# Two-layer trunk: feed-forward, sparse attention, retention and cross-attention over 512 tokens

A Trainium2 kernel in Tile, and a series of changes to it. Each change is traced through the code, then its result is given.

The kernel keeps the residual stream feature-major in eight `x` tiles of 128 by 512 and runs, for each of two layers, `ffn`, `mixer`, `xattn` and a second `ffn`. `unit` loads a weight chunk by DMA and splits it into a high and a low F32R part, and `mm3` forms a product from three matmuls that accumulate in PSUM. ScalarE does copies, squares and the Exp and Tanh activations, VectorE does arithmetic and the Newton steps of the reciprocal square root, and GpSimd adds from SBUF. Working tiles come from pools in which all tiles of one tag share a fixed number of slots, and PSUM is divided into four `mm` and four `s` banks. The framework orders every access and slot reuse by the recorded reads and writes of each tile, and the last `ffn` works in two token halves through `down_halves`.

## The inputs

The reference program's inputs, by name, type and shape:

~~~text
x: float32 [1, 512, 1024]
mem: float32 [1, 256, 1024]
ffn1_pre_g: float32 [2, 1024]
ffn1_w_gate: float32 [2, 1024, 2816]
ffn1_w_up: float32 [2, 1024, 2816]
ffn1_w_down: float32 [2, 2816, 1024]
ffn1_post_g: float32 [2, 1024]
mix_pre_g: float32 [2, 1024]
w_in: float32 [2, 1024, 3352]
cmp_pe: float32 [2, 2, 32, 64]
cmp_w1: float32 [2, 2, 2048, 256]
cmp_w2: float32 [2, 2, 256, 64]
nsa_out_g: float32 [2, 512]
ret_gn_g: float32 [2, 512]
w_out: float32 [2, 1024, 1024]
mix_post_g: float32 [2, 1024]
xa_pre_g: float32 [2, 1024]
xa_mem_g: float32 [2, 1024]
xa_wq: float32 [2, 1024, 1024]
xa_wk: float32 [2, 1024, 1024]
xa_wv: float32 [2, 1024, 1024]
xa_wo: float32 [2, 1024, 1024]
xa_post_g: float32 [2, 1024]
ffn2_pre_g: float32 [2, 1024]
ffn2_w_gate: float32 [2, 1024, 2816]
ffn2_w_up: float32 [2, 1024, 2816]
ffn2_w_down: float32 [2, 2816, 1024]
ffn2_post_g: float32 [2, 1024]
~~~

## The kernel

This version passes the check below.

~~~python
from contextlib import ExitStack
import numpy as np
import concourse.bass as bass
import concourse.tile as tile
from concourse import mybir
from concourse._compat import with_exitstack
F32 = mybir.dt.float32
F32R = mybir.dt.float32r
I32 = mybir.dt.int32
AF = mybir.ActivationFunctionType
ALU = mybir.AluOpType
AX = mybir.AxisListType
PSUM = bass.MemoryType.PSUM
P = 128
T = 512
NT = T // P
D = 1024
NC = D // P
DEPTH = 2
FF = 2816
NF = FF // P
GROUPS = ((0, 8), (8, 15), (15, 22))
HALVES = (slice(0, T // 2), slice(T // 2, T))
MEM = 256
EPS = 1e-6
NEG = -1e30
H = 8
DH = 64
NCMP = 31
RH = 4
G_F1PRE, G_F1POST, G_MIXPRE, G_MIXPOST, G_XAPRE, G_XAMEM, G_XAPOST, G_F2PRE, G_F2POST = (8 * i for i in range(9))
G_NSA, G_RET, G_W2, G_PE = 72, 76, 80, 336
NSMALL = 400
C_ID, C_ALIBI, C_VALID, C_QS = 0, 128, 640, 641
NCONST = 645
FF_UNITS = {"ffn1": ("ffn1_gu", "ffn1_dn"), "ffn2": ("ffn2_gu", "ffn2_dn")}
@with_exitstack
def trunk(ctx: ExitStack, tc: tile.TileContext, a: dict, out: bass.AP):
    nc = tc.nc
    pe, act, dve, pool = nc.tensor, nc.scalar, nc.vector, nc.gpsimd
    cp = ctx.enter_context(tc.tile_pool(name="const", bufs=1))
    wp = ctx.enter_context(tc.tile_pool(name="wts", bufs=4))
    bp = ctx.enter_context(tc.tile_pool(name="work", bufs=1))
    sp = ctx.enter_context(tc.tile_pool(name="small", bufs=12))
    pp = ctx.enter_context(tc.tile_pool(name="psum", bufs=1, space=PSUM))
    slots = {"b": 24, "xs": 16, "h": 16, "kv": 6}
    def big(name, dt=F32, shape=(P, T), tag="b"):
        return bp.tile(list(shape), dt, name=name, tag=tag, bufs=slots[tag])
    def acc(name):
        return pp.tile([P, T], F32, name=name, tag="mm", bufs=4)
    def aux(name):
        return pp.tile([P, T], F32, name=name, tag="s", bufs=4)
    def tiny(name, n, dt=F32):
        return sp.tile([P, n], dt, name=name, tag="t%d" % n, bufs=4 if n > 8 else 16)
    small = [cp.tile([P, NSMALL], F32, name=f"small{l}") for l in range(DEPTH)]
    x = [cp.tile([P, T], F32, name=f"x{c}") for c in range(NC)]
    cst = cp.tile([P, NCONST], F32, name="cst")
    ident = cst[:, C_ID : C_ID + P]
    alibi = cst[:, C_ALIBI : C_ALIBI + T]
    valid = cst[:, C_VALID : C_VALID + 1]
    def unit(src, n):
        raw = wp.tile([P, 1024], F32, name="raw", tag="raw", bufs=3)[:, :n]
        nc.sync.dma_start(raw, src)
        hi = wp.tile([P, 1024], F32R, name="whi", tag="whi", bufs=4)[:, :n]
        lo = wp.tile([P, 1024], F32R, name="wlo", tag="wlo", bufs=4)[:, :n]
        act.activation(hi, raw, AF.Copy)
        dve.tensor_tensor(lo, raw, hi.bitcast(F32), op=ALU.subtract)
        return hi, lo
    def raw_unit(src, n):
        raw = wp.tile([P, 1024], F32, name="raw", tag="raw", bufs=3)[:, :n]
        nc.sync.dma_start(raw, src)
        return raw
    nc.sync.dma_start(small[0], a["small"][0])
    nc.sync.dma_start(x[0], a["xT"][0])
    first = {0: unit(a["ffn1_gu"][0, 0, 0], 1024)}
    for c in range(1, 4):
        nc.sync.dma_start(x[c], a["xT"][c])
    first[1] = unit(a["ffn1_gu"][0, 0, 1], 1024)
    for c in range(4, NC):
        nc.sync.dma_start(x[c], a["xT"][c])
    nc.sync.dma_start(cst, a["consts"])
    nc.sync.dma_start(small[1], a["small"][1])
    half1, half2 = [], []
    for l in range(DEPTH):
        s = small[l]
        for g, lst in ((G_F1POST, half1), (G_F2POST, half2)):
            hg = cp.tile([P, NC], F32, name=f"hg{l}_{g}")
            dve.tensor_scalar(hg, s[:, g : g + NC], 0.5, None, op0=ALU.mult)
            lst.append(hg)
    def mm3(ps, ah, al, bh, bl, start, stop):
        pe.matmul(ps, ah, bh, start=start, stop=False)
        pe.matmul(ps, ah, bl, start=False, stop=False)
        pe.matmul(ps, al, bh, start=False, stop=stop)
    def split(src, name, gain=None, tag="b"):
        hi = big(name + "h", F32R, tag=tag)
        lo = big(name + "l", F32R, tag=tag)
        if gain is None:
            act.activation(hi, src, AF.Copy)
            dve.tensor_tensor(lo, src, hi.bitcast(F32), op=ALU.subtract)
        else:
            act.activation(hi, src, AF.Copy, scale=gain)
            dve.scalar_tensor_tensor(lo, src, gain, hi.bitcast(F32), op0=ALU.mult, op1=ALU.subtract)
        return hi, lo
    def newton(v, n):
        i1 = tiny("rs_i", n, I32)
        dve.tensor_scalar(i1, v.bitcast(I32), 1, None, op0=ALU.logical_shift_right)
        y = tiny("rs_y", n)
        dve.tensor_scalar(y.bitcast(I32), i1, -1.0, 1597463007.0, op0=ALU.mult, op1=ALU.add)
        for _ in range(3):
            t = tiny("rs_t", n)
            dve.tensor_tensor(t, y, y, op=ALU.mult)
            t2 = tiny("rs_u", n)
            dve.scalar_tensor_tensor(t2, t, -0.5, v, op0=ALU.mult, op1=ALU.mult)
            y2 = tiny("rs_y", n)
            dve.scalar_tensor_tensor(y2, t2, 1.5, y, op0=ALU.add, op1=ALU.mult)
            y = y2
        return y
    def sumsq(acc_t, src, c, eng):
        if c == 0:
            n = src.shape[-1]
            acc_t = big("ssq")[:, :n]
            act.activation(acc_t, src, AF.Square)
            return acc_t
        sq = big("sq")[:, : acc_t.shape[-1]]
        act.activation(sq, src, AF.Square)
        eng.tensor_tensor(acc_t, acc_t, sq, op=ALU.add)
        return acc_t
    def rms_cols(ssq, n, width):
        nt = width // P
        ps = aux("rms_ps")
        for j in range(nt):
            pe.transpose(ps[:, j * P : (j + 1) * P], ssq[:, j * P : (j + 1) * P], ident)
        t = tiny("rms_s", nt)
        dve.tensor_reduce(t, ps[:, :width].rearrange("p (j n) -> p j n", n=P), axis=AX.X, op=ALU.add)
        v = tiny("rms_v", nt)
        dve.tensor_scalar(v, t, 1.0 / n, EPS, op0=ALU.mult, op1=ALU.add)
        return newton(v, nt)
    def row_bc(cols, nt):
        ps = aux("bc_ps")
        for j in range(nt):
            pe.transpose(ps[:, j * P : (j + 1) * P], cols[:, j : j + 1].to_broadcast([P, P]), ident)
        return ps[:, : nt * P]
    xs = []
    def split_x(c, gcols, ts_=slice(0, T)):
        if len(xs) == c:
            xs.append((big("xsh", F32R, tag="xs"), big("xsl", F32R, tag="xs")))
        hi, lo = xs[c][0][:, ts_], xs[c][1][:, ts_]
        g = gcols[:, c : c + 1]
        act.activation(hi, x[c][:, ts_], AF.Copy, scale=g)
        dve.scalar_tensor_tensor(lo, x[c][:, ts_], g, hi.bitcast(F32), op0=ALU.mult, op1=ALU.subtract)
    def gcols(l, col):
        return small[l][:, col : col + NC]
    def prenorm():
        xh, xl = [h for h, _ in xs], [lo for _, lo in xs]
        xs.clear()
        ssq, part = None, None
        for c in range(4):
            ssq = sumsq(ssq, x[c], c, pool)
        for c in range(4, NC):
            part = sumsq(part, x[c], c - 4, dve)
        dve.tensor_tensor(ssq, ssq, part, op=ALU.add)
        cols = rms_cols(ssq, D, T)
        ps = row_bc(cols, NT)
        bc = big("rstd_bc")
        act.activation(bc, ps, AF.Copy)
        return xh, xl, cols, bc
    def postnorm(y, ssq, gains, nxt, ts_=slice(0, T)):
        w = ts_.stop - ts_.start
        ps = row_bc(rms_cols(ssq[:, ts_], D, w), w // P)
        for c in range(NC):
            t = big("yn")[:, :w]
            dve.scalar_tensor_tensor(t, y[c][:, ts_], gains[:, c : c + 1], ps, op0=ALU.mult, op1=ALU.mult)
            (dve if c == 0 else pool).tensor_tensor(x[c][:, ts_], x[c][:, ts_], t, op=ALU.add)
            split_x(c, nxt, ts_)
    def out_proj(src, l, oh, ol):
        y, ssq = [], None
        for c in range(NC):
            wh, wl = unit(src[l, c], 1024)
            ps = acc("ps_o")
            for k in range(NC):
                s = slice(k * P, (k + 1) * P)
                mm3(ps, wh[:, s], wl[:, s], oh[k], ol[k], k == 0, k == NC - 1)
            ssq = sumsq(ssq, ps, c, dve if c == NC - 1 else pool)
            yc = big("y")
            dve.tensor_copy(yc, ps)
            y.append(yc)
        return y, ssq
    def out_halves(src, l, oh, ol, gains, nxt):
        y, ssq, w = [], None, {}
        for c in range(NC):
            wh, wl = unit(src[l, c], 1024)
            y.append(big("y"))
            if c >= NC - 2:
                w[c] = wh, wl
                continue
            ps = acc("ps_o")
            for k in range(NC):
                s = slice(k * P, (k + 1) * P)
                mm3(ps, wh[:, s], wl[:, s], oh[k], ol[k], k == 0, k == NC - 1)
            ssq = sumsq(ssq, ps, c, pool)
            dve.tensor_copy(y[c], ps)
        for ts_ in HALVES:
            for c in w:
                ps = acc("ps_o")[:, : T // 2]
                for k in range(NC):
                    s = slice(k * P, (k + 1) * P)
                    mm3(ps, w[c][0][:, s], w[c][1][:, s], oh[k][:, ts_], ol[k][:, ts_], k == 0, k == NC - 1)
                sq = big("sq")[:, : T // 2]
                act.activation(sq, ps, AF.Square)
                dve.tensor_tensor(ssq[:, ts_], ssq[:, ts_], sq, op=ALU.add)
                dve.tensor_copy(y[c][:, ts_], ps)
            postnorm(y, ssq, gains, nxt, ts_)
    def ffn(l, which, gains, nxt, filler=None, prep=None, halves=False):
        gu, dn = FF_UNITS[which]
        if filler:
            filler()
        xh, xl, cols, bc = prenorm()
        y, ssq = [None] * NC, None
        for gi, (f0, f1) in enumerate(GROUPS):
            hh, hl = [], []
            for f in range(f0, f1):
                w = [first.pop(b) if b in first else unit(a[gu][l, f, b], 1024) for b in range(2)]
                pss = [acc("ps_gu") for _ in range(2)]
                for ts_ in HALVES if halves and f == 0 else (slice(0, T),):
                    for (wh, wl), ps in zip(w, pss):
                        for k in range(NC):
                            s = slice(k * P, (k + 1) * P)
                            mm3(ps[:, ts_], wh[:, s], wl[:, s], xh[k][:, ts_], xl[k][:, ts_], k == 0, k == NC - 1)
                g1 = big("g1")
                dve.tensor_tensor(g1, pss[0], bc, op=ALU.mult)
                th = big("th")
                act.activation(th, g1, AF.Tanh, scale=0.5)
                u1 = big("u1")
                dve.tensor_tensor(u1, pss[1], bc, op=ALU.mult)
                dve.scalar_tensor_tensor(g1, th, 1.0, g1, op0=ALU.add, op1=ALU.mult)
                dve.scalar_tensor_tensor(u1, g1, 0.5, u1, op0=ALU.mult, op1=ALU.mult)
                h_, l_ = split(u1, "h", tag="h")
                hh.append(h_)
                hl.append(l_)
            n = f1 - f0
            last = gi == len(GROUPS) - 1
            if prep and last:
                prep()
            if last and nxt is None:
                down_halves(a[dn][l], f0, n, hh, hl, y, gains)
                return
            for c in range(NC):
                wh, wl = unit(a[dn][l, c][:, f0 * P : f1 * P], n * P)
                ps = acc("ps_dn")
                for k in range(n):
                    s = slice(k * P, (k + 1) * P)
                    mm3(ps, wh[:, s], wl[:, s], hh[k], hl[k], k == 0, k == n - 1)
                if gi == 0:
                    y[c] = big("y")
                    act.activation(y[c], ps, AF.Copy)
                else:
                    dve.tensor_tensor(y[c], ps, y[c], op=ALU.add)
                if last:
                    ssq = sumsq(ssq, y[c], c, dve if c == NC - 1 else pool)
        postnorm(y, ssq, gains, nxt)
    def down_halves(src, f0, n, hh, hl, y, gains):
        w = []
        for c in range(NC):
            if c < 4:
                wh, wl = unit(src[c][:, f0 * P : (f0 + n) * P], n * P)
                w.append([(wh[:, k * P : (k + 1) * P], wl[:, k * P : (k + 1) * P]) for k in range(n)])
            else:
                raw = raw_unit(src[c][:, f0 * P : (f0 + n) * P], n * P)
                parts = []
                for k0 in (0, 4):
                    m = min(4, n - k0) * P
                    h_, l_ = big("dh", F32R, tag="xs")[:, :m], big("dl", F32R, tag="xs")[:, :m]
                    act.activation(h_, raw[:, k0 * P : k0 * P + m], AF.Copy)
                    dve.tensor_tensor(l_, raw[:, k0 * P : k0 * P + m], h_.bitcast(F32), op=ALU.subtract)
                    parts += [(h_[:, k * P : (k + 1) * P], l_[:, k * P : (k + 1) * P]) for k in range(m // P)]
                w.append(parts)
        for ts_ in HALVES:
            ssq = None
            for c in range(NC):
                ps = acc("ps_dn")[:, : T // 2]
                for k in range(n):
                    mm3(ps, w[c][k][0], w[c][k][1], hh[k][:, ts_], hl[k][:, ts_], k == 0, k == n - 1)
                dve.tensor_tensor(y[c][:, ts_], ps, y[c][:, ts_], op=ALU.add)
                ssq = sumsq(ssq, y[c][:, ts_], c, dve if c == NC - 1 else pool)
            ps = row_bc(rms_cols(ssq, D, T // 2), NT // 2)
            for c in range(NC):
                t = big("yn")[:, : T // 2]
                dve.scalar_tensor_tensor(t, y[c][:, ts_], gains[:, c : c + 1], ps, op0=ALU.mult, op1=ALU.mult)
                (dve if c % 2 == 0 else pool).tensor_tensor(x[c][:, ts_], x[c][:, ts_], t, op=ALU.add)
                nc.sync.dma_start(out[c][:, ts_], x[c][:, ts_])
    mem_rows = {}
    kv = {}
    def mem_norm():
        ssq = None
        for c in range(NC):
            m = bp.tile([P, MEM], F32, name="memc", tag="mc", bufs=3)
            nc.scalar.dma_start(m, a["memT"][c])
            ssq = sumsq(ssq, m, c, pool)
        cols = rms_cols(ssq, D, MEM)
        ps = row_bc(cols, 2)
        bc = cp.tile([P, MEM], F32, name="mem_bc")
        act.activation(bc, ps, AF.Copy)
        keep = cp.tile([P, 2], F32, name="mem_cols")
        dve.tensor_copy(keep, cols)
        mem_rows["bc"], mem_rows["cols"] = bc, keep
    def mem_split(l):
        mh, ml = [], []
        for c in range(NC):
            m = bp.tile([P, MEM], F32, name="memc", tag="mc", bufs=3)
            nc.scalar.dma_start(m, a["memT"][c])
            hl = big("memg", F32R, tag="xs").rearrange("p (s m) -> p s m", s=2)
            g = small[l][:, G_XAMEM + c : G_XAMEM + c + 1]
            act.activation(hl[:, 0], m, AF.Copy, scale=g)
            dve.scalar_tensor_tensor(hl[:, 1], m, g, hl[:, 0].bitcast(F32), op0=ALU.mult, op1=ALU.subtract)
            mh.append(hl[:, 0])
            ml.append(hl[:, 1])
        kv["m", l] = (mh, ml)
    def mem_keys(l, c0, c1):
        mh, ml = kv["m", l]
        for c in range(c0, c1):
            wh, wl = unit(a["wk"][l, c], 1024)
            ps = acc("ps_mk")[:, :MEM]
            for k in range(NC):
                s = slice(k * P, (k + 1) * P)
                mm3(ps, wh[:, s], wl[:, s], mh[k], ml[k], k == 0, k == NC - 1)
            if c % 2 == 0:
                kv["k", l, c // 2] = big("mk", shape=(P, 2, MEM), tag="kv")
            dve.tensor_tensor(kv["k", l, c // 2][:, c % 2], ps, mem_rows["bc"], op=ALU.mult)
    def mem_values(l, half):
        mh, ml = kv["m", l]
        ps = [acc("ps_mv") for _ in range(2)]
        for kg in range(4):
            wh, wl = unit(a["wv"][l, half, kg], 1024)
            for kk in range(2):
                k = kg * 2 + kk
                s = slice(kk * 512, (kk + 1) * 512)
                for m in range(2):
                    ms = slice(m * P, (m + 1) * P)
                    mm3(ps[m], mh[k][:, ms], ml[k][:, ms], wh[:, s], wl[:, s], k == 0, k == NC - 1)
        for m in range(2):
            t = big("mv", tag="kv")
            act.activation(t, ps[m], AF.Copy, scale=mem_rows["cols"][:, m : m + 1])
            kv["v", l, m, half] = t
    def mixer(l, nxt, filler=None, prep=None):
        sm = small[l]
        if filler:
            filler()
        xh, xl, cols, bc = prenorm()
        def fm(j):
            wh, wl = unit(a["win_fm"][l, j], 1024)
            ps = acc("ps_fm")
            for k in range(NC):
                s = slice(k * P, (k + 1) * P)
                mm3(ps, wh[:, s], wl[:, s], xh[k], xl[k], k == 0, k == NC - 1)
            return ps
        def fm_plain(j, name, tag="b"):
            t = big(name, tag=tag)
            dve.tensor_tensor(t, fm(j), bc, op=ALU.mult)
            return t
        def tm(src, n, per):
            ps = [acc("ps_tm") for _ in range(NT)]
            for k0 in range(0, NC, per):
                kn = min(per, NC - k0)
                wh, wl = unit(src[:, k0 * n : (k0 + kn) * n], kn * n)
                for kk in range(kn):
                    k = k0 + kk
                    s = slice(kk * n, (kk + 1) * n)
                    for i in range(NT):
                        ts_ = slice(i * P, (i + 1) * P)
                        mm3(ps[i][:, :n], xh[k][:, ts_], xl[k][:, ts_], wh[:, s], wl[:, s], k == 0, k == NC - 1)
            return ps
        kb = sp.tile([P, 4, 64], F32, name="kb", tag="kb", bufs=1)
        vb = big("vb", shape=(P, 2, 256))
        pool.memset(kb, 0.0)
        pool.memset(vb, 0.0)
        def blocks(v, kc_f):
            f = [big("cf", shape=(P, 8, 2, 32)) for _ in range(2)]
            for hf in range(2):
                pool.memset(f[hf][:, :, :, NCMP:], 0.0)
                for par in range(2):
                    for g in range(2):
                        rows = slice(g * DH, (g + 1) * DH)
                        src = kc_f[rows].rearrange("p (n l b) -> p b l n", l=8, b=2)[:, par]
                        dst = f[hf][par * DH : (par + 1) * DH, :, g, :NCMP]
                        p0 = G_PE + v * 32 + par * 16 + hf * 8
                        dve.tensor_tensor(dst, src[:, :, hf : hf + NCMP],
                                          sm[rows, p0 : p0 + 8].unsqueeze(2).to_broadcast([DH, 8, NCMP]), op=ALU.add)
            return f
        def compress(v, f, ph, u0, u1):
            for u in range(u0, u1):
                w1 = raw_unit(a["cmp_w1"][l, v][:, u * 1024 : (u + 1) * 1024], 1024)
                for q4 in range(4):
                    lp = u * 4 + q4
                    rhs = f[lp // 8][:, lp % 8].rearrange("p g n -> p (g n)")
                    for hc in range(2):
                        pe.matmul(ph[hc], w1[:, q4 * 256 + hc * P : q4 * 256 + (hc + 1) * P], rhs,
                                  start=lp == 0, stop=lp == 15)
        def hidden(ph):
            hid = big("hid")[:, :128].rearrange("p (c g n) -> p c g n", c=2, g=2)
            th = big("hth")[:, :128].rearrange("p (c g n) -> p c g n", c=2, g=2)
            for hc in range(2):
                p3 = ph[hc].rearrange("p (g n) -> p g n", g=2)
                act.activation(th[:, hc], p3, AF.Tanh, scale=0.5)
                dve.scalar_tensor_tensor(hid[:, hc], th[:, hc], 1.0, p3, op0=ALU.add, op1=ALU.mult)
            return hid
        def compressed(v, hid):
            w2 = sm[:, G_W2 + v * P : G_W2 + (v + 1) * P].rearrange("p (c d) -> p c d", c=2)
            if v == 0:
                w2d = big("w2d", shape=(P, 2, 2, 128))[:, :, :, :DH]
                for u in range(2):
                    pool.tensor_copy(w2d[:, :, u], w2)
                w2f = big("w2f")[:, :256]
                pool.tensor_copy(w2f.rearrange("p (c u d) -> p c u d", c=2, u=2), w2d)
                pk = aux("ps_kc")[:, :64]
                for hc in range(2):
                    pe.matmul(pk, w2f[:, hc * P : (hc + 1) * P], hid[:, hc].rearrange("p g n -> p (g n)"),
                              start=hc == 0, stop=hc == 1)
                for c in range(4):
                    g = c // 2
                    for u in range(2):
                        r = slice(u * DH, (u + 1) * DH)
                        dve.tensor_scalar(kb[r, c, u * 32 : u * 32 + 32], pk[r, g * 32 : g * 32 + 32],
                                          0.5 * 2.0 ** -(2 * c + u + 1), None, op0=ALU.mult)
            else:
                for g in range(2):
                    h4 = big("h4")[:, :256].rearrange("p (c r n) -> p c r n", c=2, r=4)
                    for r in range(4):
                        pool.tensor_copy(h4[:, :, r], hid[:, :, g])
                    pv = aux("ps_vc")[:, :DH]
                    for hc in range(2):
                        pe.matmul(pv, h4[:, hc].rearrange("p r n -> p (r n)"), w2[:, hc], start=hc == 0, stop=hc == 1)
                    for r in range(4):
                        rs = slice(r * 32, (r + 1) * 32)
                        dve.tensor_scalar(vb[rs, g, r * DH : (r + 1) * DH], pv[rs], 0.5, None, op0=ALU.mult)
        cf = [blocks(v, fm_plain(6 + v, "kvc")) for v in range(2)]
        q = []
        ph = [aux("ps_hid")[:, :64] for _ in range(2)]
        for c in range(4):
            t = big("q")
            dve.scalar_tensor_tensor(t, fm(c), cst[:, C_QS + c : C_QS + c + 1], bc, op0=ALU.mult, op1=ALU.mult)
            q.append(t)
            compress(0, cf[0], ph, c, c + 1)
        hid_k = hidden(ph)
        ph = [aux("ps_hid")[:, :64] for _ in range(2)]
        ksel = []
        for b in range(2):
            ksel.append(fm_plain(4 + b, "ksel"))
            compress(1, cf[1], ph, 2 * b, 2 * b + 2)
            if b == 0:
                compressed(0, hid_k)
        hid_v = hidden(ph)
        vsel = [big("vsel", shape=(P, 2, 256)) for _ in range(2)]
        gates = sp.tile([P, NT, 24], F32, name="gates", tag="gates", bufs=2)
        for i, ps in enumerate(tm(a["win_vg"][l], 280, 3)):
            act.activation(vsel[i // 2][:, i % 2], ps[:, :256], AF.Copy, scale=cols[:, i : i + 1])
            act.activation(gates[:, i], ps[:, 256:280], AF.Copy, scale=cols[:, i : i + 1])
        compressed(1, hid_v)
        act.activation(gates, gates, AF.Tanh, scale=0.5)
        dve.tensor_scalar(gates, gates, 0.5, 0.5, op0=ALU.mult, op1=ALU.add)
        g0 = gates[:, 0].rearrange("p (h b) -> p h b", b=3)[:, :, 0]
        dve.tensor_scalar(g0, g0, valid, None, op0=ALU.mult)
        o_nsa = bp.tile([P, NT, T], F32, name="onsa", tag="onsa", bufs=1)
        tcm = []
        for u in range(2):
            t = big("tcm", shape=(P, 2, H, 32))
            nc.sync.dma_start(t, a["tcmp"][:, u * 512 : (u + 1) * 512].rearrange("p (i h n) -> p i h n", i=2, h=H))
            tcm += [t[:, 0], t[:, 1]]
        def cmp_attn(i):
            ps = aux("ps_cs")[:, :256]
            for c in range(4):
                pe.matmul(ps[:, c * 64 : (c + 1) * 64], q[c][:, i * P : (i + 1) * P], kb[:, c], start=True, stop=True)
            pc = big("cp")[:, :256]
            s = pc.rearrange("p (h n) -> p h n", h=H)
            dve.tensor_tensor(s, ps.rearrange("p (h n) -> p h n", h=H), tcm[i], op=ALU.add)
            m = tiny("cmx", H)
            dve.tensor_reduce(m, s, axis=AX.X, op=ALU.max)
            dve.tensor_tensor(s, s, m.unsqueeze(2).to_broadcast([P, H, 32]), op=ALU.subtract)
            act.activation(pc, pc, AF.Exp)
            sm_ = tiny("csm", H)
            dve.tensor_reduce(sm_, s, axis=AX.X, op=ALU.add)
            r = tiny("crc", H)
            dve.reciprocal(r, sm_)
            r2 = tiny("crg", H)
            dve.tensor_tensor(r2, r, gates[:, i].rearrange("p (h b) -> p h b", b=3)[:, :, 0], op=ALU.mult)
            pt = aux("ps_ct")
            for g in range(2):
                pe.transpose(pt[:, g * P : (g + 1) * P], pc[:, g * P : (g + 1) * P], ident)
            pT = big("cpT")[:, :256]
            act.activation(pT, pt[:, :256], AF.Copy)
            po = aux("ps_co")
            for g in range(2):
                pe.matmul(po[:, g * 256 : (g + 1) * 256], pT[:, g * P : (g + 1) * P], vb[:, g], start=True, stop=True)
            dve.tensor_tensor(o_nsa[:, i].rearrange("p (h d) -> p h d", h=H), po.rearrange("p (h d) -> p h d", h=H),
                              r2.unsqueeze(2).to_broadcast([P, H, DH]), op=ALU.mult)
        kst = {}
        def stack_keys(g):
            rows = slice(g * DH, (g + 1) * DH)
            other = slice((1 - g) * DH, (2 - g) * DH)
            for b in range(2):
                kh, kl = big("ksth", F32R), big("kstl", F32R)
                act.activation(kh[rows], ksel[b][rows], AF.Copy)
                act.activation(kh[other], ksel[b][rows], AF.Copy)
                dve.tensor_tensor(kl[rows], ksel[b][rows], kh[rows].bitcast(F32), op=ALU.subtract)
                dve.tensor_tensor(kl[other], ksel[b][rows], kh[rows].bitcast(F32), op=ALU.subtract)
                kst[b, g] = (kh, kl)
        def head_query(h):
            odd = h % 2
            own = slice(odd * DH, (odd + 1) * DH)
            oth = slice((1 - odd) * DH, (2 - odd) * DH)
            q2 = big("q2", F32R)
            src = q[h // 2][own]
            act.activation(q2[own], src, AF.Copy)
            dve.tensor_tensor(q2[oth], src, q2[own].bitcast(F32), op=ALU.subtract)
            return q2
        def head_scores(h, b, q2):
            sums = tiny("ssum", NT)
            kh, kl = kst[b, h // 4]
            pr = [None] * NT
            pr[3] = big("p")
            t = big("p")
            pr[2], pr[0] = t[:, :384], t[:, 384:]
            pr[1] = big("p")[:, :256]
            lo = None
            for i in (3, 2, 1, 0):
                n = (i + 1) * P
                nn = max(n, 256)
                if i > 1:
                    ps = aux("ps_s")
                else:
                    lo = aux("ps_s") if i == 1 else lo
                    ps = lo[:, i * 256 : (i + 1) * 256]
                qq = q2[:, i * P : (i + 1) * P]
                pe.matmul(ps[:, :nn], qq, kh[:, :nn], start=True, stop=False)
                pe.matmul(ps[:, :nn], qq, kl[:, :nn], start=False, stop=True)
                m = tiny("smx", 1)
                dve.tensor_tensor_reduce(pr[i], ps[:, :n], alibi[:, T - n :], scale=-(2.0 ** -(h + 1)), scalar=3.0e38,
                                         op0=ALU.add, op1=ALU.min, accum_out=m)
                act.activation(pr[i], pr[i], AF.Exp, bias=m, scale=-1.0, accum_out=sums[:, i : i + 1])
            return pr, sums
        def head_out(h, b, pr, sums):
            g = h // 4
            col = b * P + g * DH
            po = aux("ps_po")[:, :256].rearrange("p (i d) -> p i d", i=NT)
            for grp in ((3,), (2, 0), (1,)):
                pt = aux("ps_pt")
                pT = big("pT")
                w, blk = 0, {}
                for i in grp:
                    for j in range(i + 1):
                        pe.transpose(pt[:, w : w + P], pr[i][:, j * P : (j + 1) * P], ident)
                        blk[i, j] = pT[:, w : w + P]
                        w += P
                if b == 0 and len(grp) == 1:
                    dve.tensor_copy(pT[:, :w], pt[:, :w])
                else:
                    act.activation(pT[:, :w], pt[:, :w], AF.Copy)
                for i in grp:
                    for j in range(i + 1):
                        pe.matmul(po[:, i], blk[i, j], vsel[j // 2][:, j % 2, col : col + DH], start=j == 0, stop=j == i)
            rc = tiny("src", NT)
            dve.reciprocal(rc, sums)
            rg = tiny("srg", NT)
            dve.tensor_tensor(rg, rc, gates[:, :, h * 3 + 1 + b], op=ALU.mult)
            ob = big("ob")[:, :256].rearrange("p (i d) -> p i d", i=NT)
            dve.tensor_tensor(ob, po, rg.unsqueeze(2).to_broadcast([P, NT, DH]), op=ALU.mult)
            oi = o_nsa[:, :, h * DH : (h + 1) * DH]
            pool.tensor_tensor(oi, oi, ob, op=ALU.add)
        for i in range(NT):
            cmp_attn(i)
        prev = None
        for h in range(H):
            if h % 4 == 0:
                stack_keys(h // 4)
            q2 = head_query(h)
            for b in range(2):
                cur = (h, b) + head_scores(h, b, q2)
                if prev:
                    head_out(*prev)
                prev = cur
        head_out(*prev)
        qr = [fm_plain(8 + h, "qr", "h") for h in range(RH)]
        kr = [fm_plain(12 + h, "kr", "h") for h in range(RH)]
        vr = []
        for i, ps in enumerate(tm(a["win_vr"][l], 512, 2)):
            t = big("vr", tag="h")
            act.activation(t, ps, AF.Copy, scale=cols[:, i : i + 1])
            vr.append(t)
        gr = []
        for i, ps in enumerate(tm(a["win_gr"][l], 512, 2)):
            t = big("gr", tag="h")
            act.activation(t, ps, AF.Copy, scale=cols[:, i : i + 1])
            gr.append(t)
        sq = tiny("nsq", NT)
        for i in range(NT):
            t = big("sq")
            act.activation(t, o_nsa[:, i], AF.Square, accum_out=sq[:, i : i + 1])
        v = tiny("nsv", NT)
        dve.tensor_scalar(v, sq, 1.0 / 512, EPS, op0=ALU.mult, op1=ALU.add)
        r = newton(v, NT)
        for i in range(NT):
            dve.tensor_scalar(o_nsa[:, i], o_nsa[:, i], r[:, i : i + 1], None, op0=ALU.mult)
        oh, ol = [], []
        def to_fm(c, tiles):
            pt = aux("ps_ot")
            for i in range(NT):
                pe.transpose(pt[:, i * P : (i + 1) * P], tiles[i], ident)
            h_, l_ = split(pt, "o", sm[:, G_NSA + c : G_NSA + c + 1], tag="h")
            oh.append(h_)
            ol.append(l_)
        def ret_scores(h):
            dec = big("dec")
            nc.scalar.dma_start(dec, a["decay"][h])
            t = big("ra")
            at = [big("ra"), t[:, :384], big("ra")[:, :256], t[:, 384:]]
            for j in range(NT):
                n = T - j * P
                ps = aux("ps_rs")
                pe.matmul(ps[:, :n], kr[h][:, j * P : (j + 1) * P], qr[h][:, j * P :], start=True, stop=True)
                dve.tensor_tensor(at[j], ps[:, :n], dec[:, :n], op=ALU.mult)
            return at
        def ret_out(h, at):
            po = aux("ps_ro").rearrange("p (i e) -> p i e", i=NT)
            for i in range(NT):
                for j in range(i + 1):
                    pe.matmul(po[:, i], at[j][:, (i - j) * P : (i - j + 1) * P], vr[j][:, h * P : (h + 1) * P],
                              start=j == 0, stop=j == i)
            st = tiny("bst", 24).rearrange("p (i s) -> p i s", i=NT)
            mv = tiny("bmv", 8).rearrange("p (i s) -> p i s", i=NT)
            for i in range(NT):
                dve.bn_stats(st[:, i], po[:, i])
            for i in range(NT):
                dve.bn_aggr(mv[:, i], st[:, i])
            v = tiny("gn_v", NT)
            dve.tensor_scalar(v, mv[:, :, 1], EPS, None, op0=ALU.add)
            r = newton(v, NT)
            on = big("oret", shape=(P, NT, P))
            for i in range(NT):
                dve.tensor_scalar(on[:, i], po[:, i], mv[:, i, 0:1], r[:, i : i + 1], op0=ALU.subtract, op1=ALU.mult)
            for i in range(NT):
                dve.scalar_tensor_tensor(on[:, i], on[:, i], 0.5, gr[i][:, h * P : (h + 1) * P], op0=ALU.mult, op1=ALU.mult)
            return on
        ats = [ret_scores(h) for h in range(RH)]
        for i in range(NT):
            th = big("th")
            act.activation(th, gr[i], AF.Tanh, scale=0.5)
            dve.scalar_tensor_tensor(gr[i], th, 1.0, gr[i], op0=ALU.add, op1=ALU.mult)
        for c in range(4):
            to_fm(c, [o_nsa[:, i, c * P : (c + 1) * P] for i in range(NT)])
        ons = [ret_out(h, ats[h]) for h in range(RH)]
        for h in range(RH):
            to_fm(4 + h, [ons[h][:, i] for i in range(NT)])
        if prep:
            prep()
        y, ssq = out_proj(a["wout"], l, oh, ol)
        postnorm(y, ssq, gcols(l, G_MIXPOST), nxt)
    def xattn(l, nxt, filler=None, mid=None, prep=None, halves=False):
        kk, vv = {}, {}
        def pair(t, name):
            hi, lo = big(name + "h", F32R), big(name + "l", F32R)
            act.activation(hi, t, AF.Copy)
            dve.tensor_tensor(lo, t, hi.bitcast(F32), op=ALU.subtract)
            return hi, lo
        def split_kv(h):
            hi, lo = pair(kv["k", l, h].rearrange("p c m -> p (c m)"), "xk")
            for c in range(2):
                kk[2 * h + c] = (hi[:, c * MEM : (c + 1) * MEM], lo[:, c * MEM : (c + 1) * MEM])
            if h % 2 == 0:
                for m in range(2):
                    vv[m, h // 2] = pair(kv["v", l, m, h // 2], "xv")
        if l > 0:
            split_kv(0)
        if filler:
            filler()
        xh, xl, cols, bc = prenorm()
        oh, ol = [], []
        for h in range(4):
            if h > 0 or l == 0:
                split_kv(h)
            qs = []
            for c in range(2 * h, 2 * h + 2):
                wh, wl = unit(a["wq"][l, c], 1024)
                ps = acc("ps_xq")
                for k in range(NC):
                    s = slice(k * P, (k + 1) * P)
                    mm3(ps, wh[:, s], wl[:, s], xh[k], xl[k], k == 0, k == NC - 1)
                t = big("xq")
                dve.tensor_tensor(t, ps, bc, op=ALU.mult)
                qs.append(split(t, "xq"))
            if mid and h == 0:
                mid()
            pTh, pTl = [], []
            pn = []
            for ip in range(2):
                ps = aux("ps_xs").rearrange("p (i m) -> p i m", i=2)
                for ii in range(2):
                    i = ip * 2 + ii
                    ts_ = slice(i * P, (i + 1) * P)
                    for c in range(2):
                        k_h, k_l = kk[2 * h + c]
                        mm3(ps[:, ii], qs[c][0][:, ts_], qs[c][1][:, ts_], k_h, k_l, c == 0, c == 1)
                m = tiny("xmx", 2)
                dve.tensor_reduce(m, ps, axis=AX.X, op=ALU.max)
                nm = tiny("xnm", 2)
                dve.tensor_scalar(nm, m, -1.0 / 16, None, op0=ALU.mult)
                p_ = big("xp", shape=(P, 2, MEM))
                sm2 = tiny("xsm", 2)
                for ii in range(2):
                    act.activation(p_[:, ii], ps[:, ii], AF.Exp, bias=nm[:, ii : ii + 1], scale=1.0 / 16,
                                   accum_out=sm2[:, ii : ii + 1])
                rc = tiny("xrc", 2)
                dve.reciprocal(rc, sm2)
                for ii in range(2):
                    dve.tensor_scalar(p_[:, ii], p_[:, ii], rc[:, ii : ii + 1], None, op0=ALU.mult)
                pn.append(p_)
            for m in range(2):
                pt = aux("ps_xt")
                for i in range(NT):
                    pe.transpose(pt[:, i * P : (i + 1) * P], pn[i // 2][:, i % 2, m * P : (m + 1) * P], ident)
                h_, l_ = split(pt, "xpT")
                pTh.append(h_)
                pTl.append(l_)
            for c in range(2):
                f = 2 * h + c
                ps = aux("ps_xo")
                fs = slice((f % 4) * P, (f % 4 + 1) * P)
                for m in range(2):
                    v_h, v_l = vv[m, f // 4]
                    mm3(ps, v_h[:, fs], v_l[:, fs], pTh[m], pTl[m], m == 0, m == 1)
                h_, l_ = split(ps, "xo", tag="h")
                oh.append(h_)
                ol.append(l_)
        if prep:
            prep()
        if halves:
            out_halves(a["wo"], l, oh, ol, gcols(l, G_XAPOST), nxt)
        else:
            y, ssq = out_proj(a["wo"], l, oh, ol)
            postnorm(y, ssq, gcols(l, G_XAPOST), nxt)
    def keys(l, c0, c1):
        return lambda: mem_keys(l, c0, c1)
    def values(l, *halves):
        return lambda: [mem_values(l, h) for h in halves]
    def split_mem(l):
        return lambda: mem_split(l)
    def first_prep():
        mem_norm()
        mem_split(0)
    for c in range(NC):
        split_x(c, gcols(0, G_F1PRE))
    ffn(0, "ffn1", half1[0], gcols(0, G_MIXPRE), prep=first_prep)
    mixer(0, gcols(0, G_XAPRE), filler=keys(0, 0, 7), prep=split_mem(0))
    xattn(0, gcols(0, G_F2PRE), filler=lambda: (mem_keys(0, 7, 8), mem_values(0, 0)), mid=values(0, 1), prep=split_mem(1))
    ffn(0, "ffn2", half2[0], gcols(1, G_F1PRE), filler=keys(1, 0, 4), prep=split_mem(1))
    ffn(1, "ffn1", half1[1], gcols(1, G_MIXPRE), filler=keys(1, 4, 8), prep=split_mem(1))
    mixer(1, gcols(1, G_XAPRE), filler=values(1, 0), prep=split_mem(1))
    xattn(1, gcols(1, G_F2PRE), filler=values(1, 1), halves=True)
    ffn(1, "ffn2", half2[1], None, halves=True)
def _tiles(w):
    k, n = w.shape
    return np.ascontiguousarray(w.reshape(k // P, P, n // P, P).transpose(2, 1, 0, 3)).reshape(n // P, P, k)
def _rows(w):
    k, n = w.shape
    return np.ascontiguousarray(w.reshape(k // P, P, n).transpose(1, 0, 2)).reshape(P, k // P * n)
def _cols(v):
    return v.reshape(-1, P).T
def _consts():
    f = np.float32
    p = np.arange(P)[:, None]
    c = np.arange(T)[None, :]
    dist = (c - 384) - p
    alibi = np.where(dist <= 0, dist.astype(np.float64), NEG)
    valid = (np.arange(P) >= 31)[:, None]
    qs = np.stack([2.0 ** (2 * k + np.arange(P) // DH + 1.0) * DH ** -0.5 for k in range(4)], axis=1)
    consts = np.concatenate([np.eye(P), alibi, valid, qs], axis=1).astype(f)
    decay = []
    for h in range(RH):
        gamma = 1.0 - 2.0 ** (-5.0 - h)
        e = c - p
        decay.append(np.where(e >= 0, gamma ** np.maximum(e, 0), 0.0) * P ** -0.5)
    t = (np.arange(NT)[None, :] * P + p)[:, :, None, None]
    n = np.arange(32)[None, None, None, :]
    slope = (2.0 ** -(np.arange(H) + 1.0))[None, None, :, None]
    tc_ = np.where((16 * n + 31 <= t) & (n < NCMP), -slope * (t - (16 * n + 15.5)), NEG)
    return consts, np.stack(decay).astype(f), tc_.astype(f).reshape(P, NT * H * 32)
def layout(i):
    f = {k: np.asarray(v) for k, v in i.items()}
    o = {}
    o["consts"], o["decay"], o["tcmp"] = _consts()
    o["xT"] = np.ascontiguousarray(f["x"][0].T).reshape(NC, P, T)
    o["memT"] = np.ascontiguousarray(f["mem"][0].T).reshape(NC, P, MEM)
    small = []
    for l in range(DEPTH):
        s = [_cols(f[n][l]) for n in ("ffn1_pre_g", "ffn1_post_g", "mix_pre_g", "mix_post_g", "xa_pre_g", "xa_mem_g",
                                      "xa_post_g", "ffn2_pre_g", "ffn2_post_g", "nsa_out_g", "ret_gn_g")]
        w2 = f["cmp_w2"][l].reshape(2, 2, P, DH).transpose(2, 0, 1, 3).reshape(P, 256)
        pe = f["cmp_pe"][l].reshape(2, 16, 2, DH).transpose(3, 0, 2, 1).reshape(DH, 64)
        small.append(np.concatenate(s + [w2, np.concatenate([pe, pe], axis=0)], axis=1))
    o["small"] = np.stack(small)
    for w in ("ffn1", "ffn2"):
        o[w + "_gu"] = np.stack([np.stack([_tiles(f[f"{w}_w_gate"][l]), _tiles(f[f"{w}_w_up"][l])], axis=1)
                                 for l in range(DEPTH)])
        o[w + "_dn"] = np.stack([_tiles(f[f"{w}_w_down"][l]) for l in range(DEPTH)])
    wi = f["w_in"]
    fmc = np.concatenate([np.arange(0, 512), np.arange(768, 896), np.arange(1024, 1152), np.arange(512, 768),
                          np.arange(1304, 2328)])
    vgc = np.concatenate([np.arange(896, 1024), np.arange(1152, 1304)])
    o["win_fm"] = np.stack([_tiles(wi[l][:, fmc]) for l in range(DEPTH)])
    o["win_vg"] = np.stack([_rows(wi[l][:, vgc]) for l in range(DEPTH)])
    o["win_vr"] = np.stack([_rows(wi[l][:, 2328:2840]) for l in range(DEPTH)])
    o["win_gr"] = np.stack([_rows(wi[l][:, 2840:3352]) for l in range(DEPTH)])
    o["cmp_w1"] = np.stack([np.stack([_rows(f["cmp_w1"][l, v]) for v in range(2)]) for l in range(DEPTH)])
    o["wout"] = np.stack([_tiles(f["w_out"][l]) for l in range(DEPTH)])
    for n in ("wq", "wk", "wo"):
        o[n] = np.stack([_tiles(f["xa_" + n][l]) for l in range(DEPTH)])
    o["wv"] = np.ascontiguousarray(f["xa_wv"].reshape(DEPTH, 4, 2, P, 2, 512).transpose(0, 4, 1, 3, 2, 5)
                                   ).reshape(DEPTH, 2, 4, P, 1024)
    return {k: np.ascontiguousarray(v) for k, v in o.items()}
def kernel(**inputs):
    import concourse.bacc as _bacc
    from concourse.bass_utils import run_bass_kernel_spmd as _run
    nc = _bacc.Bacc("TRN2", target_bir_lowering=False, num_devices=1)
    arrays, aps = {}, {}
    for name, v in layout(inputs).items():
        arrays[f"in_{name}_dram"] = v
        aps[name] = nc.dram_tensor(f"in_{name}_dram", v.shape, mybir.dt.from_np(v.dtype), kind="ExternalInput").ap()
    out = nc.dram_tensor("out_0_dram", (NC, P, T), F32, kind="ExternalOutput").ap()
    with tile.TileContext(nc) as tc:
        trunk(tc, aps, out)
    r = _run(nc, [arrays], core_ids=[0])
    y = r.results[0]["out_0_dram"].reshape(D, T)
    return np.ascontiguousarray(y.T)[None]
~~~

## The check

Each version is built for the chip and then run in the instruction-level simulator with its race detector on. The run must end, and the outputs must be finite and agree with the reference within bounds. A version can fail by a data race (a PSUM bank conflict among them), a semaphore race, a deadlock, NaN or inf, wrong values, a read of memory that it has not written, or a refusal by the build. The simulator fills memory that was never written with NaN and refuses most reads of bytes that still belong to an earlier tile. Tile gives a tile its slot at its first write; tiles of one tag take their slots in the order in which the code first writes them, while other ready work may be reordered; a deadlock over slots is found when the kernel is built.

## Change 1, to the kernel above

~~~diff
--- before.py
+++ after.py
@@ -43,7 +43,7 @@
     bp = ctx.enter_context(tc.tile_pool(name="work", bufs=1))
     sp = ctx.enter_context(tc.tile_pool(name="small", bufs=12))
     pp = ctx.enter_context(tc.tile_pool(name="psum", bufs=1, space=PSUM))
-    slots = {"b": 24, "xs": 16, "h": 16, "kv": 6}
+    slots = {"b": 28, "xs": 16, "h": 16, "kv": 6}
     def big(name, dt=F32, shape=(P, T), tag="b"):
         return bp.tile(list(shape), dt, name=name, tag=tag, bufs=slots[tag])
     def acc(name):
~~~

The change raises the slot count of tag `b` in the `work` pool from 24 to 28 and leaves every other pool and tag as it was. Two things are to be checked: whether all the SBUF pools together still fit in the usable bytes of a partition, and whether every `b` tile, such as those held through `mixer`, still gets a slot whose earlier tile has been released.

The `work` pool has four tags with 2,048-byte slots: `b` 28, `xs` 16, `h` 16 and `kv` 6. These 66 slots take 135,168 bytes of a partition, and three `mc` slots of 1,024 and the `onsa` slot of 8,192 make 146,432. `const` needs 23,324 before padding: two `small` tiles 3,200, eight `x` tiles 16,384, `cst` 2,580, four `hg` tiles 128, `mem_bc` 1,024 and `mem_cols` 8. `wts` has 3 + 4 + 4 slots of 4,096, or 45,056.

The Trainium skill's page "SBUF — State Buffer" gives 224 KiB less 16 KiB of descriptor scratch, which is about 208 KiB. `const` and `wts` leave about 144,400, so `work` is about 2,000 bytes too large, with `small` still to be placed.

In the head loop of `mixer`, `bc`, four `q`, two `ksel`, two `vsel` and four stacked key tiles stay live. These are 13 `b` slots, and four extra slots hold back no release. That place holds, but the pools do not fit and the build refuses the kernel.

Verdict: the build refuses it.

Result: the version was refused by the build.

~~~text
ValueError: Not enough space for pool "work" with 143 kb per partition, max_allocated=0 in MemoryType.SB. There was 141.03125 kb per partition left
  Pool allocated at kernel.py:43
  line 828, in kernel: trunk(tc, aps, out)
~~~

## Change 2, to the kernel above

~~~diff
--- before.py
+++ after.py
@@ -52,6 +52,8 @@
         return pp.tile([P, T], F32, name=name, tag="s", bufs=4)
     def tiny(name, n, dt=F32):
         return sp.tile([P, n], dt, name=name, tag="t%d" % n, bufs=4 if n > 8 else 16)
+    ones = cp.tile([P, 64], F32, name="ones")
+    dve.memset(ones, 1.0)
     small = [cp.tile([P, NSMALL], F32, name=f"small{l}") for l in range(DEPTH)]
     x = [cp.tile([P, T], F32, name=f"x{c}") for c in range(NC)]
     cst = cp.tile([P, NCONST], F32, name="cst")
@@ -61,8 +63,8 @@
     def unit(src, n):
         raw = wp.tile([P, 1024], F32, name="raw", tag="raw", bufs=3)[:, :n]
         nc.sync.dma_start(raw, src)
-        hi = wp.tile([P, 1024], F32R, name="whi", tag="whi", bufs=4)[:, :n]
-        lo = wp.tile([P, 1024], F32R, name="wlo", tag="wlo", bufs=4)[:, :n]
+        hi = wp.tile([P, 1024], F32R, name="whi", tag="whi", bufs=3)[:, :n]
+        lo = wp.tile([P, 1024], F32R, name="wlo", tag="wlo", bufs=3)[:, :n]
         act.activation(hi, raw, AF.Copy)
         dve.tensor_tensor(lo, raw, hi.bitcast(F32), op=ALU.subtract)
         return hi, lo
~~~

The change adds a constant tile `ones` filled by a VectorE memset, and lowers the `whi` and `wlo` buffers in `unit` from 4 to 3. Two things are to be checked: whether the `whi` and `wlo` tiles that `down_halves` keeps live across both `HALVES` fit in their slots, and whether `ffn` can take its gate and up pairs, including those in `first`, from three slots.

`down_halves` builds `w` for all eight chunks before its first matmul. For `c < 4` it calls `unit` and keeps slices of that chunk's `whi` and `wlo`, and `mm3` reads them in both passes of `for ts_ in HALVES`. Four tiles of each tag are therefore live together. Chunks 0, 1 and 2 take the three `whi` slots, and chunk 3's `act.activation(hi, raw, AF.Copy)` waits for one to be released.

Chunk 0's tile is released after its second-half matmuls, which write the ninth `ps_dn` tile of the call. Tiles of tag `mm` are first written in code order, so the fourth `ps_dn`, chunk 3 of the first half, must be written before it. The first matmul into that tile reads `w[3][0][0]`, the `whi` tile without a slot. Chunks 1 and 2 are held in the same way, and the circle is closed.

In `ffn` a gate and up pair, the one in `first` included, holds two slots, and each tile is free after its own matmuls. Three slots serve that loop, but `down_halves` deadlocks.

Verdict: it deadlocks.

Result: the version deadlocked.

~~~text
DeadlockException: Deadlock detected!
Tile whi_19740 (needed by I-19742, InstActivation from kernel.py::68) is waiting for a slot of tag 'whi' (without tag= or offset=, a tile's tag is its name) of pool 'wts' (bufs=3); all of that tag's slots are held by whi_19722, whi_19728, whi_19734.
If the tiles on a line above must be live at the same time, raise bufs= for their tag or give some of them another tag.
  line 829, in kernel: with tile.TileContext(nc) as tc:
~~~

## Change 3, to the kernel above

~~~diff
--- before.py
+++ after.py
@@ -185,6 +185,38 @@
             dve.tensor_copy(yc, ps)
             y.append(yc)
         return y, ssq
+    def out_mixed(src, l, parts, bc):
+        (h1, l1), (h2, l2) = parts
+        y, ssq = [], None
+        w = {}
+        def half(c, oh, ol, k0):
+            wh, wl = w[c]
+            ps = acc("ps_o")
+            for k in range(4):
+                s = slice((k0 + k) * P, (k0 + k + 1) * P)
+                mm3(ps, wh[:, s], wl[:, s], oh[k], ol[k], k == 0, k == 3)
+            return ps
+        def scaled(c):
+            t = big("yn")
+            ps = half(c, h1, l1, 0)
+            dve.tensor_tensor(t, ps, bc(), op=ALU.mult)
+            return t
+        def both(c, t):
+            nonlocal ssq
+            ps = half(c, h2, l2, 4)
+            yc = big("y")
+            dve.tensor_tensor(yc, ps, t, op=ALU.add)
+            ssq = sumsq(ssq, yc, c, dve if c == NC - 1 else pool)
+            y.append(yc)
+        for c in range(3):
+            w[c] = unit(src[l, c], 1024)
+        ts = [scaled(c) for c in range(3)]
+        for c in range(3):
+            both(c, ts[c])
+        for c in range(3, NC):
+            w[c] = unit(src[l, c], 1024)
+            both(c, scaled(c))
+        return y, ssq
     def out_halves(src, l, oh, ol, gains, nxt):
         y, ssq, w = [], None, {}
         for c in range(NC):
@@ -261,7 +293,7 @@
     def down_halves(src, f0, n, hh, hl, y, gains):
         w = []
         for c in range(NC):
-            if c < 4:
+            if c < 3:
                 wh, wl = unit(src[c][:, f0 * P : (f0 + n) * P], n * P)
                 w.append([(wh[:, k * P : (k + 1) * P], wl[:, k * P : (k + 1) * P]) for k in range(n)])
             else:
~~~

The change defines a helper `out_mixed` that nothing calls yet, and makes `down_halves` take three rather than four weight chunks through `unit`, the rest through `raw_unit` and `xs` tiles. Two things are to be checked: whether the `dh` and `dl` tiles live across both `HALVES` fit in the 16 `xs` slots, and whether the three `raw` buffers are released in time for each later `raw_unit` load.

The last entry of `GROUPS` is `(15, 22)`, so `n` is 7 and `for k0 in (0, 4)` makes parts of 4 and 3 blocks. Each part takes one `dh` and one `dl` of tag `xs`, which is four slots per chunk. Chunks 3 to 7 need 20 slots, and the tag has 16. The 16 are free of `xh` and `xl` once the gate and up matmuls end, and chunks 3 to 6 then fill them all. The first `dh` of chunk 7 waits.

All these tiles are read in both passes of `HALVES`. Chunk 3's are released after its second-half matmuls, which write the twelfth `ps_dn`. Tag `mm` is first written in code order, so the eighth `ps_dn`, chunk 7 of the first half, comes earlier, and its first matmul reads the `dh` that has no slot. The circle is closed.

Chunk 7's `raw` takes a buffer from one of chunks 4 to 6, whose activations and subtractions all have slots and can finish. The raw buffers hold, and `out_mixed` emits nothing uncalled, but the build meets a deadlock.

Verdict: it deadlocks.

Result: the version deadlocked.

~~~text
DeadlockException: Deadlock detected!
Tile dh_19778 (needed by I-19780, InstActivation from kernel.py::305) is waiting for a slot of tag 'xs' of pool 'work' (bufs=16); all of that tag's slots are held by dh_19738, dh_19742, dh_19748, dh_19752, dh_19758, dh_19762, dh_19768, dh_19772, dl_19739, dl_19743, dl_19749, dl_19753, dl_19759, dl_19763, dl_19769, dl_19773.
If the tiles on a line above must be live at the same time, raise bufs= for their tag or give some of them another tag.
  line 859, in kernel: with tile.TileContext(nc) as tc:
~~~

## Change 4, to the kernel above

~~~diff
--- before.py
+++ after.py
@@ -52,6 +52,8 @@
         return pp.tile([P, T], F32, name=name, tag="s", bufs=4)
     def tiny(name, n, dt=F32):
         return sp.tile([P, n], dt, name=name, tag="t%d" % n, bufs=4 if n > 8 else 16)
+    ones = cp.tile([P, 64], F32, name="ones")
+    dve.memset(ones, 1.0)
     small = [cp.tile([P, NSMALL], F32, name=f"small{l}") for l in range(DEPTH)]
     x = [cp.tile([P, T], F32, name=f"x{c}") for c in range(NC)]
     cst = cp.tile([P, NCONST], F32, name="cst")
@@ -129,16 +131,14 @@
         nt = width // P
         ps = aux("rms_ps")
         for j in range(nt):
-            pe.transpose(ps[:, j * P : (j + 1) * P], ssq[:, j * P : (j + 1) * P], ident)
-        t = tiny("rms_s", nt)
-        dve.tensor_reduce(t, ps[:, :width].rearrange("p (j n) -> p j n", n=P), axis=AX.X, op=ALU.add)
+            pe.matmul(ps[:, j * 64 : (j + 1) * 64], ssq[:, j * P : (j + 1) * P], ones, start=True, stop=True)
         v = tiny("rms_v", nt)
-        dve.tensor_scalar(v, t, 1.0 / n, EPS, op0=ALU.mult, op1=ALU.add)
+        dve.tensor_scalar(v, ps[:, : nt * 64].rearrange("p (j n) -> p j n", n=64)[:, :, 0], 1.0 / n, EPS, op0=ALU.mult, op1=ALU.add)
         return newton(v, nt)
     def row_bc(cols, nt):
         ps = aux("bc_ps")
         for j in range(nt):
-            pe.transpose(ps[:, j * P : (j + 1) * P], cols[:, j : j + 1].to_broadcast([P, P]), ident)
+            pe.matmul(ps[:, j * P : (j + 1) * P], cols[:, j : j + 1].to_broadcast([P, P]), ident, start=True, stop=True)
         return ps[:, : nt * P]
     xs = []
     def split_x(c, gcols, ts_=slice(0, T)):
~~~

The change replaces the transposes in `rms_cols` and `row_bc` with matmuls, against a new constant `ones` and against `ident`, and drops the `tensor_reduce`. Two things are to be checked: whether column 0 of each 64-wide block of `rms_ps` holds the per-token sum of `ssq` over partitions, and whether the `row_bc` matmul puts `cols[:, j]` along the free axis on every partition.

In `rms_cols` the stationary operand is `ssq[:, j * P : (j + 1) * P]`, with features on partitions and 128 tokens on columns, and the moving operand is `ones`, 128 by 64. The product `lhsT.T @ rhs` gives for each token the sum over 128 partitions, repeated in 64 columns. With `nt` at most 4 the blocks fill at most 256 of the bank's 512 columns. Each has `start=True`; the Trainium skill's page "PSUM — Partial Sum Buffer" states that this clears bits and leaves data, so earlier blocks survive. `[:, :, 0]` picks one written column per block, and `v` is `[P, nt]`. Column 0 holds the sum that the reduction formed.

In `row_bc` the stationary element at (k, m) is `cols[k, j]` for every m. Against `ident` the sum over k leaves `cols[n, j]` at column n of every partition m, which is the row wanted.

The memset of `ones` is a recorded write that the matmuls wait for. Its 256 bytes bring the four pools, with each slot padded to a multiple of 32 bytes, to 211,136 of about 212,800 bytes, so both places hold within the memory.

Verdict: it passes the check.

Result: the version passed the check.

## Change 5, to the kernel above

~~~diff
--- before.py
+++ after.py
@@ -578,6 +578,19 @@
                     head_out(*prev)
                 prev = cur
         head_out(*prev)
+        def put(src, c, tag="h"):
+            return split(src, "o", sm[:, G_NSA + c : G_NSA + c + 1], tag=tag)
+        nsa = [put(o_nsa[c], c, "b") for c in range(4)]
+        ssq = None
+        for c in range(4):
+            ssq = sumsq(ssq, o_nsa[c], c, dve if c == 3 else pool)
+        nsa_bc = []
+        def nsa_row():
+            if not nsa_bc:
+                t = big("nsa_bc")
+                act.activation(t, row_bc(rms_cols(ssq, 512, T), NT), AF.Copy)
+                nsa_bc.append(t)
+            return nsa_bc[0]
         qr = [fm_plain(8 + h, "qr", "h") for h in range(RH)]
         kr = [fm_plain(12 + h, "kr", "h") for h in range(RH)]
         vr = []
@@ -590,16 +603,6 @@
             t = big("gr", tag="h")
             act.activation(t, ps, AF.Copy, scale=cols[:, i : i + 1])
             gr.append(t)
-        sq = tiny("nsq", NT)
-        for i in range(NT):
-            t = big("sq")
-            act.activation(t, o_nsa[:, i], AF.Square, accum_out=sq[:, i : i + 1])
-        v = tiny("nsv", NT)
-        dve.tensor_scalar(v, sq, 1.0 / 512, EPS, op0=ALU.mult, op1=ALU.add)
-        r = newton(v, NT)
-        for i in range(NT):
-            dve.tensor_scalar(o_nsa[:, i], o_nsa[:, i], r[:, i : i + 1], None, op0=ALU.mult)
-        oh, ol = [], []
         def to_fm(c, tiles):
             pt = aux("ps_ot")
             for i in range(NT):
~~~

The change adds `put`, `nsa` and `nsa_row` to `mixer` after the last `head_out`, and removes the `o_nsa` normalisation together with the line that creates `oh` and `ol`. Two things are to be checked: whether `o_nsa[c]` selects the `[P, T]` operand that `split` and `sumsq` expect, and whether `to_fm` and `out_proj` still find `oh` and `ol` defined and hold normalised values.

`o_nsa` is made by `bp.tile([P, NT, T], F32, name="onsa", tag="onsa", bufs=1)`, with dimensions 128, 4 and 512, the first being the partition. `o_nsa[c]` indexes that first dimension and leaves `NT` by `T`, an operand of 4 rows. `cmp_attn` writes a token block as `o_nsa[:, i]`, with the partition dimension kept. `put` hands the 4-row operand to `split`, where `hi` comes from `big` with shape `(P, T)`. With a gain given, the line is `act.activation(hi, src, AF.Copy, scale=gain)`, whose output has 128 partitions and whose input has 4. One engine instruction carries a single partition count, so the build refuses it.

`to_fm` still runs `oh.append(h_)`, and `out_proj(a["wout"], l, oh, ol)` still reads both names. The removed `oh, ol = [], []` was their only assignment in `mixer`, so the name lookup would fail. `nsa_row` is never called, so `to_fm` would also transpose unnormalised values. Both faults stand after `nsa = [put(o_nsa[c], c, "b") for c in range(4)]`, so the partition mismatch is met first.

Verdict: the build refuses it.

Result: the version was refused by the build.

~~~text
AssertionError: activation partition size mismatch: AP[0] has 128 partitions, AP[1] has 4 partitions
  line 754, in trunk: mixer(0, gcols(0, G_XAPRE), filler=keys(0, 0, 7), prep=split_mem(0))
  line 583, in mixer: nsa = [put(o_nsa[c], c, "b") for c in range(4)]
  line 582, in put: return split(src, "o", sm[:, G_NSA + c : G_NSA + c + 1], tag=tag)
  line 101, in split: act.activation(hi, src, AF.Copy, scale=gain)
~~~

## Change 6, to the kernel above

~~~diff
--- before.py
+++ after.py
@@ -43,7 +43,7 @@
     bp = ctx.enter_context(tc.tile_pool(name="work", bufs=1))
     sp = ctx.enter_context(tc.tile_pool(name="small", bufs=12))
     pp = ctx.enter_context(tc.tile_pool(name="psum", bufs=1, space=PSUM))
-    slots = {"b": 24, "xs": 16, "h": 16, "kv": 6}
+    slots = {"b": 28, "xs": 16, "h": 16, "kv": 6}
     def big(name, dt=F32, shape=(P, T), tag="b"):
         return bp.tile(list(shape), dt, name=name, tag=tag, bufs=slots[tag])
     def acc(name):
@@ -52,6 +52,8 @@
         return pp.tile([P, T], F32, name=name, tag="s", bufs=4)
     def tiny(name, n, dt=F32):
         return sp.tile([P, n], dt, name=name, tag="t%d" % n, bufs=4 if n > 8 else 16)
+    ones = cp.tile([P, 64], F32, name="ones")
+    dve.memset(ones, 1.0)
     small = [cp.tile([P, NSMALL], F32, name=f"small{l}") for l in range(DEPTH)]
     x = [cp.tile([P, T], F32, name=f"x{c}") for c in range(NC)]
     cst = cp.tile([P, NCONST], F32, name="cst")
~~~

The change raises the slot count of tag `b` from 24 to 28 and adds a constant tile `ones`, filled by a VectorE memset and read by nothing. Two things are to be checked: whether the write to `ones` with no later reader is accepted by the build and the race detector, and whether the enlarged `work` pool and the `const` pool fit in a partition beside the others.

`dve.memset(ones, 1.0)` is the only instruction that touches `ones`. The tile comes from `const`, where its tag is its own name and no other tile shares the slot. A data race needs two accesses, and here there is one; this write that nobody reads breaks no rule of the check. That place holds.

The `work` pool now has 28 + 16 + 16 + 6 slots of 2,048 bytes, or 135,168, with 3,072 for `mc` and 8,192 for `onsa`: 146,432 bytes per partition. `const` held 23,324 bytes before padding in `small`, `x`, `cst`, `hg`, `mem_bc` and `mem_cols`, and the 64 floats of `ones` make it 23,580. `wts` takes eleven slots of 4,096, or 45,056.

The Trainium skill's page "SBUF — State Buffer" leaves about 208 KiB after the descriptor scratch. `const` and `wts` leave about 144,200 bytes of that, about 2,300 fewer than `work` needs, and `small` needs room as well. The raised `b` count alone costs 8,192 bytes, so the build refuses the kernel at `work`.

Verdict: the build refuses it.

Result: the version was refused by the build.

~~~text
ValueError: Not enough space for pool "work" with 143 kb per partition, max_allocated=0 in MemoryType.SB. There was 140.78125 kb per partition left
  Pool allocated at kernel.py:43
  line 830, in kernel: trunk(tc, aps, out)
~~~
